# A change to a kernel

A Trainium2 kernel in Tile. Each change is traced through the code before it is run; then its result is given, and at the end why.

## The inputs

From the reference program:

~~~python
D_MODEL = 1024
BATCH = 1
SEQ = 512
DEPTH = 2
HEAD_DIM = 64
FOX_HEADS = 8
NSA_HEADS = 8
NSA_KV_HEADS = 2
NSA_GROUP = NSA_HEADS // NSA_KV_HEADS
CMP_BLOCK = 32
CMP_STRIDE = 16
CMP_HIDDEN = 4 * HEAD_DIM
SEL_BLOCK = 64
SEL_TOPK = 16
WINDOW = 512
Q_BLOCK = 128
ROPE_THETA = 500000.0
ROPE_DIM = HEAD_DIM // 4
D_FF = 4 * D_MODEL
RMS_EPS = 1e-6
FORGET_BIAS_INIT = 3.0
FORCE_SCORE = 1e6
NEG_BIG = -1e30
FOX_W = FOX_HEADS * HEAD_DIM
NSA_W = NSA_HEADS * HEAD_DIM
KV_W = NSA_KV_HEADS * HEAD_DIM
SPLITS = (FOX_W, FOX_W, FOX_W, FOX_HEADS, NSA_W, 6 * KV_W, 3 * NSA_HEADS, D_MODEL, D_MODEL)
D_IN = sum(SPLITS)
kernel_name = 'hybrid_fox_nsa_block'
_drawn_inputs = setup_inputs
def setup_inputs(seed: int = 0) -> dict:
    key = jax.random.key(seed)
    ks = jax.random.split(key, 17)
    f32 = jnp.float32
    nrm = lambda k, shape, fan_in: jax.random.normal(k, shape, f32) * fan_in ** -0.5
    return {
        'x': jax.random.normal(ks[0], (BATCH, SEQ, D_MODEL), f32),
        'norm_mix': 1.0 + 0.02 * jax.random.normal(ks[1], (DEPTH, D_MODEL), f32),
        'w_in': nrm(ks[2], (DEPTH, D_MODEL, D_IN), D_MODEL),
        'b_forget': FORGET_BIAS_INIT + 0.1 * jax.random.normal(ks[3], (DEPTH, FOX_HEADS), f32),
        'cmp_pos': 0.02 * jax.random.normal(ks[4], (DEPTH, 2, CMP_BLOCK, HEAD_DIM), f32),
        'cmp_w1': nrm(ks[5], (DEPTH, 2, CMP_BLOCK * HEAD_DIM, CMP_HIDDEN), CMP_BLOCK * HEAD_DIM),
        'cmp_b1': 0.02 * jax.random.normal(ks[6], (DEPTH, 2, CMP_HIDDEN), f32),
        'cmp_w2': nrm(ks[7], (DEPTH, 2, CMP_HIDDEN, HEAD_DIM), CMP_HIDDEN),
        'cmp_b2': 0.02 * jax.random.normal(ks[8], (DEPTH, 2, HEAD_DIM), f32),
        'w_o_fox': nrm(ks[9], (DEPTH, FOX_W, D_MODEL), FOX_W),
        'w_o_nsa': nrm(ks[10], (DEPTH, NSA_W, D_MODEL), NSA_W),
        'w_out': nrm(ks[11], (DEPTH, D_MODEL, D_MODEL), D_MODEL),
        'norm_mlp': 1.0 + 0.02 * jax.random.normal(ks[12], (DEPTH, D_MODEL), f32),
        'w_up': nrm(ks[13], (DEPTH, D_MODEL, D_FF), D_MODEL),
        'w_down': 0.5 * nrm(ks[14], (DEPTH, D_FF, D_MODEL), D_FF),
        'norm_final': 1.0 + 0.02 * jax.random.normal(ks[15], (D_MODEL,), f32),
    }
def setup_inputs(seed=0):
    import zlib
    import numpy as np
    out = dict(_drawn_inputs(seed))
    spreads = {}
    factors = {'norm_mix': 6.233,
     'b_forget': 3.511,
     'cmp_pos': 8.0,
     'cmp_b1': 8.0,
     'cmp_b2': 7.141,
     'norm_mlp': 3.565,
     'norm_final': 2.855}
    for name, (base, spread) in spreads.items():
        noise = np.random.default_rng([zlib.crc32(name.encode()), seed]).standard_normal(out[name].shape)
        drawn = base * np.exp(spread * noise) if base else spread * noise
        out[name] = __import__('jax').numpy.asarray(drawn.astype(out[name].dtype))
    for name, factor in factors.items():
        out[name] = (out[name] * factor).astype(out[name].dtype)
    return out
~~~

## The kernel

This version passes the check below. Parts that the changes do not touch are left out, as marked.

~~~python
from collections import deque
from contextlib import ExitStack
import numpy as np
import concourse.bacc as bacc
import concourse.bass as bass
import concourse.tile as tile
from concourse import mybir
# ... lines 8 to 13 stand in the diff
L = 2
D = 1024
T = 512
KT = D // 128
NB = T // 128
HD = 64
NEG = -1e30
BIG = 3.0e38
SWAP = [8, 9, 10, 11, 12, 13, 14, 15, 0, 1, 2, 3, 4, 5, 6, 7] + list(range(16, 32))
C_QA, C_KA, C_VA, C_F, C_QB = 0, 512, 1024, 1536, 1544
C_KC, C_VC, C_KS, C_VS, C_KW, C_VW = (2056 + 128 * i for i in range(6))
C_G, C_GA, C_GB = 2824, 2848, 3872
COLS = dict(b1=4, b2k=1, pos_k=16, pos_v=16, w2k=256, w2v=128, bf=8, b2v=64)
OFF, N_SMALL = {}, 0
for _n, _w in COLS.items():
    OFF[_n] = N_SMALL
    N_SMALL += _w
CONST = dict(ident=128, mask=512, cmask=128, rowv=4, ccmp=32, scmp=32)
COFF, N_CONST = {}, 0
for _n, _w in CONST.items():
    COFF[_n] = N_CONST
    N_CONST += _w
def rope_tables(pos):
    inv = np.float32(500000.0) ** (-np.arange(8, dtype=np.float32) / np.float32(8))
    ang = pos.astype(np.float32)[:, None] * inv.astype(np.float32)[None, :]
    cos, sin = np.cos(ang).astype(np.float32), np.sin(ang).astype(np.float32)
    c = np.ones((HD, len(pos)), np.float32)
    s = np.zeros((HD, len(pos)), np.float32)
    c[:8], c[8:16] = cos.T, cos.T
    s[:8], s[8:16] = -sin.T, sin.T
    return np.concatenate([c, c]), np.concatenate([s, s])
def constants():
    t = {}
    p = np.arange(128)
    t["ident"] = np.eye(128, dtype=np.float32)
    m = np.zeros((128, T), np.float32)
    m[:, 384:] = np.where(p[None, :] > p[:, None], NEG, 0.0)
    t["mask"] = m
    q = np.arange(NB)[None, :] * 128 + p[:, None]
    end = np.arange(32) * 16 + 31
    ok = (end[None, None, :] <= q[:, :, None]) & (np.arange(32) < 31)[None, None, :]
    t["cmask"] = np.where(ok, 0.0, NEG).astype(np.float32).reshape(128, 128)
    t["rowv"] = (q >= 31).astype(np.float32)
    cc, cs = rope_tables(np.arange(32) * 16 + 31)
    t["ccmp"], t["scmp"] = cc, cs
    return t
def col_blocks(w):
    k, m = w.shape
    return np.ascontiguousarray(w.reshape(k // 128, 128, m // 128, 128).transpose(2, 1, 0, 3))
def row_chunks(w):
    return np.ascontiguousarray(w.reshape(4, 2, 128, w.shape[1]).transpose(0, 2, 1, 3))
def layout(a):
    d = {}
    d["xT"] = np.ascontiguousarray(a["x"].reshape(T, D).T.reshape(KT, 128, T))
    wb, wva, wg2, wo, wout, wup, wt, w1, small = ([] for _ in range(9))
    for l in range(L):
        w = a["w_in"][l]
        order = []
        for p in range(4):
            order += [C_KA + 128 * p, C_QA + 128 * p]
        order += [C_KC, C_VC, C_KS, C_KW] + [C_QB + 128 * p for p in range(4)]
        order += [C_GA + 128 * m for m in range(8)] + [C_GB + 128 * m for m in range(8)]
        cols = np.concatenate([np.arange(c, c + 128) for c in order])
        wb.append(col_blocks(w[:, cols]))
        wva.append(row_chunks(w[:, C_VA:C_VA + 512]))
        g2 = np.concatenate([w[:, C_VS:C_VS + 128], w[:, C_VW:C_VW + 128],
                             w[:, C_F:C_F + 8], w[:, C_G:C_G + 24]], axis=1)
        wg2.append(row_chunks(g2))
        both = []
        for name in ("w_o_fox", "w_o_nsa"):
            b = col_blocks(a[name][l])
            both.append(b.reshape(4, 2, 128, 4 * 128).transpose(0, 2, 1, 3))
        wo.append(np.stack(both))
        wout.append(col_blocks(a["w_out"][l]))
        wup.append(col_blocks(a["w_up"][l]))
        wd = a["w_down"][l]
        e = wd.reshape(4, 2, 2, 2, 128, 2, 512)
        wt.append(np.stack([e[:, :, :, k, :, d].transpose(0, 1, 3, 2, 4).reshape(4, 2, 128, 1024)
                            for k, d in ((0, 0), (0, 1), (1, 1), (1, 0))], 1))
        w1.append(a["cmp_w1"][l].reshape(2, 8, 2, 128, 256).transpose(0, 1, 3, 2, 4))
# ... lines 94 to 103 left out
        small.append(np.concatenate([s[n] for n in COLS], axis=1))
# ... lines 105 to 115 left out
def run(*gens):
    for g in gens:
        for _ in g:
            pass
class Body:
    def __init__(self, ctx, tc, nc, a):
        self.tc, self.nc, self.a = tc, nc, a
        P = lambda name, bufs, **kw: ctx.enter_context(tc.tile_pool(name=name, bufs=bufs, **kw))
        self.cp = P("cp", 1)
        self.sb = P("sb", 1)
        self.sm = P("sm", 1)
        self.ps = P("ps", 2, space=bass.MemoryType.PSUM)
        self.dp = P("dp", 1, space=bass.MemoryType.DRAM)
    BUFS = dict(raw=2, wh=2, wl=2, uh=8, ul=8, oh=8, ol=8, va=4, kd=2, q2=3, vn=1, e=2, t2=13, tmp=3,
                hl=1, r=1, crs=2, sx=4, small=1, cc=1, s4=8, e0=2, big=1, kcz=1, g4=2)
    MOVED = ("hl", "kd", "q2")
    def t(self, tag, shape, dt=F32, name=None):
        pool = self.sm if tag in self.MOVED else self.sb
        return pool.tile(shape, dt, name=name or tag, tag=tag, bufs=self.BUFS[tag])
    def p(self, tag):
        return self.ps.tile([128, 512], F32, name="ps_" + tag, tag=tag, bufs=2)
    def fetch(self):
        if self.plan and self.plan[0] is not None:
            src, n = self.plan.popleft()
            tag = self.raws.popleft() if self.raws else "raw"
            raw = self.t(tag, [128, 1024], name="raw")
            self.nc.sync.dma_start(raw[:, :n], src)
            self.loaded.append((raw, src, n))
    def convert(self):
# ... lines 145 to 149 left out
        raw, src, n = self.loaded.popleft()
# ... lines 151 to 155 left out
        nc.scalar.copy(h[:, :n], raw[:, :n])
        nc.vector.tensor_tensor(lo[:, :n], raw[:, :n], h[:, :n].bitcast(F32), op=OP.subtract)
        self.split.append((h, lo, src, n))
        self.fetch()
    def weights(self, src, n=1024):
        if not self.split:
            self.convert()
        h, lo, s, m = self.split.popleft()
        assert str(s) == str(src) and m == n, (s, src, n)
# ... lines 165 to 170 left out
    def gemm(self, ps, w, k0, xs, ks=8, start=True, stop=True):
        h, lo = w
        mm = self.nc.tensor.matmul
        for i in range(ks):
            xh, xl = xs[i]
            c = slice((k0 + i) * 128, (k0 + i + 1) * 128)
# ... lines 177 to 184 left out
    def block(self, src, xs, done, tag="mm"):
        w = self.weights(src)
        ps = self.p(tag)
        yield from self.gemm(ps, w, 0, xs)
        done(ps)
    def make_u(self, x, g, k):
        nc = self.nc
        h = self.t("uh", [128, T], F32R)
        lo = self.t("ul", [128, T], F32R)
        nc.scalar.activation(h, x, AF.Copy, scale=g[:, k:k + 1])
        nc.vector.scalar_tensor_tensor(lo, x, g[:, k:k + 1], h.bitcast(F32), op0=OP.mult, op1=OP.subtract)
# ... lines 196 to 215 left out
    def table(self, f, after):
        self.nc.scalar.activation(self.t("s4", [128, 1], name="warm"), after[:, :1], f)
    def rstd(self, acc, tags=("O", "O"), wait=iter(()), exp=True, copy=True):
        nc = self.nc
        n = acc[0].shape[-1] // 128
        ps = self.p(tags[0])
        for b in range(n):
            for i, t in enumerate(acc):
                nc.tensor.matmul(ps[:, 2 * b:2 * b + 2], t[:, b * 128:(b + 1) * 128],
                                 self.ones2, start=i == 0, stop=i == len(acc) - 1)
        v, s, y, z = (self.t("s4", [128, NB], name=k)[:, :n] for k in "vsyz")
        nc.vector.tensor_scalar(v, ps[:, 0:2 * n:2], 1.0 / D, 1e-6, op0=OP.mult, op1=OP.add)
        nc.scalar.activation(s, v, AF.Sqrt)
        if exp:
            self.table(AF.Exp, s)
        nc.vector.reciprocal(y, s)
        nc.vector.tensor_mul(z, y, y)
        nc.vector.scalar_tensor_tensor(z, z, -0.5, v, op0=OP.mult, op1=OP.mult)
        rc = self.t("g4", [128, NB], name="rcol")[:, :n]
# ... lines 235 to 237 left out
        ps = self.p(tags[1])[:, :128 * n]
        for b in range(n):
            nc.tensor.matmul(ps[:, b * 128:(b + 1) * 128], rc[:, b:b + 1].to_broadcast([128, 128]), self.ident,
                             start=True, stop=True)
        if not copy:
            return ps, rc
        R = self.t("r", [128, T], name="R")[:, :128 * n]
        nc.scalar.copy(R, ps)
        return R, rc
    CHUNKS = ((0, 1, 2, 3), (2, 3, 0, 1))
    def token_proj(self, srcs, n, banks, u, chunks):
        mm = self.nc.tensor.matmul
        for c in chunks:
            first = len(srcs[c]) == 2
            parts = []
            for j in range(2):
                if len(u) <= 2 * c + j:
                    self.first_u(u, 2 * c + j)
                if first:
                    h, lo = self.weights(srcs[c][j], n)
                    parts.append((h[:, :n], lo[:, :n]))
            if not first:
                h, lo = self.weights(srcs[c][0], 2 * n)
                if len(srcs[0]) == 2 and c == 1:
                    self.setup()
                parts = [(h[:, j * n:(j + 1) * n], lo[:, j * n:(j + 1) * n]) for j in range(2)]
            for j in range(2):
                uh, ul = u[2 * c + j]
                h, lo = parts[j]
                first, last = c == chunks[0] and j == 0, c == chunks[-1] and j == 1
                for b in range(NB):
                    s = slice(b * 128, (b + 1) * 128)
                    mm(banks[b][:, :n], uh[:, s], h, start=first, stop=False)
                    mm(banks[b][:, :n], uh[:, s], lo, start=False, stop=False)
                    mm(banks[b][:, :n], ul[:, s], h, start=False, stop=last)
                if j == 0:
                    self.ahead()
                yield
    def roped(self, ps):
        nc = self.nc
        sh = self.t("tmp", [128, T])
        nc.vector.stream_shuffle(sh, ps, SWAP)
        o = self.t("tmp", [128, T])
        nc.vector.tensor_mul(o, ps, self.CRS[:, 0])
        nc.vector.tensor_tensor(sh, sh, self.CRS[:, 1], op=OP.mult)
        nc.vector.tensor_tensor(o, o, sh, op=OP.add)
        return o
    def scaled(self, ps):
        o = self.t("tmp", [128, T])
        self.nc.vector.tensor_mul(o, ps, self.R)
        return o
    def hilo(self, x, scale, hl=None):
        nc = self.nc
        if hl is None:
            h, lo = (self.t("sx", [128, T], F32R, name="qs") for _ in range(2))
        else:
            h, lo = hl[:, 0], hl[:, 1]
        nc.scalar.activation(h, x, AF.Copy, scale=scale)
        nc.vector.scalar_tensor_tensor(lo, x, scale, h.bitcast(F32), op0=OP.mult, op1=OP.subtract)
        return h, lo
    def k_pair(self, x, fox=None, branch=None):
        hl = self.t("hl", [128, 2, T], F32R)
        self.hilo(x, 1.0, hl)
        if branch == 1:
            for e in range(2):
                for f in range(2):
                    self.nc.gpsimd.dma_start(self.kk[f * 64:(f + 1) * 64, :, e, 1].bitcast(F32),
                                             hl[e * 64:(e + 1) * 64, :, :128].bitcast(F32))
        kd = self.t("kd", [128, 2, 2, T], F32R)
        for e in range(2):
            for f in range(2):
                (self.nc.gpsimd if branch == 1 else self.nc.sync).dma_start(
                    kd[f * 64:(f + 1) * 64, e].bitcast(F32), hl[e * 64:(e + 1) * 64].bitcast(F32))
            if fox is not None:
                h = 2 * fox + e
                for f in range(2):
                    self.nc.sync.dma_start(kd[64 + f:65 + f, e, 1].rearrange("p (b t) -> p b t", b=NB).bitcast(F32),
                                           self.CC[32 * f + h:32 * f + h + 25:8].bitcast(F32))
        if branch == 0:
            for e in range(2):
                self.nc.gpsimd.tensor_copy(self.kk[:, :, e, 0], kd[:, e, :, :128].bitcast(F32))
        return kd
    def q_pair(self, x, fox=False):
        hl = self.hilo(x, 0.125, self.t("hl", [128, 2, T], F32R) if fox else None)
        q2 = self.t("q2", [128, 2, T], F32R)
        for e in range(2):
            for f in range(2):
                self.nc.sync.dma_start(q2[f * 64:(f + 1) * 64, e].bitcast(F32),
                                         hl[f][e * 64:(e + 1) * 64].bitcast(F32))
        if not fox:
            self.qs.append(hl)
            return q2
        qx = []
        for e in range(2):
            t = self.t(("oh", "ol")[e], [128, T], F32R, name="qx")
            self.nc.gpsimd.memset(t[64:128].bitcast(F32), 0.0)
            self.nc.gpsimd.memset(t[64:66].bitcast(F32), 1.0)
# ... lines 335 to 355 stand in the diff
            qs = q[:, i * 128:(i + 1) * 128]
            keys = k[:, :, :w]
            nc.tensor.matmul(ps[:, :w], qs, keys[:, 0], start=True, stop=False)
# ... lines 359 to 394 stand in the diff
        if u.get("first", True):
            u["O"][0] = self.p("O")
        O = u["O"][0]
# ... lines 398 to 404 stand in the diff
                nc.tensor.matmul(O[:, T - n:], v, pt[g][f][:, o:o + n],
                                 start=first and b == 0 and f == 0, stop=last and b == 3 and f == 1)
            yield
        if "after" in u:
            u["after"]()
    def out_half(self, O, o, e):
        nc = self.nc
        t = self.t("tmp", [128, T])
        s, f = slice(64 * e, 64 * e + 64), slice(64 * (1 - e), 64 * (1 - e) + 64)
        nc.scalar.copy(t[s], O[f])
        nc.vector.tensor_add(o[s], O[s], t[s])
    def out_pair(self, o):
        nc = self.nc
        h = self.t("oh", [128, T], F32R)
        lo = self.t("ol", [128, T], F32R)
        nc.scalar.copy(h, o)
        nc.vector.tensor_sub(lo, o, h.bitcast(F32))
        return h, lo
    def attend(self, units, fill, rate, lead):
        n = len(units)
        owed = 0.0
        for _ in range(lead):
            next(fill)
        for t in range(n + 2):
            gens = []
            if t < n:
                while not units[t]["ready"]():
# ... lines 432 to 438 stand in the diff
                for g in list(gens):
                    try:
                        next(g)
                    except StopIteration:
                        gens.remove(g)
                owed += rate
                while owed >= 1.0:
                    owed -= 1.0
                    next(fill, None)
        run(fill)
    def softmax_part(self, e, ps, sums):
        nc = self.nc
        mx = self.t("s4", [128, 1], name="mx")
        with self.tc.high_priority(20):
            nc.vector.tensor_tensor_reduce(e, ps, self.mask[:, T - e.shape[-1]:], -1.0, BIG, OP.add, OP.min, mx)
            nc.scalar.activation(e, e, AF.Exp, bias=mx, scale=-1.0, accum_out=sums)
    def pair_rows(self, P):
        A = P["kind"] == 0
        if A:
            E = [self.t("e", [128, 1280], name="E") for _ in range(2)]
            return [[E[e][:, 64 * i * (i + 1):64 * (i + 1) * (i + 2)] for i in range(NB)] for e in range(2)]
        one, two, three = (self.t("t2", [128, T], name="E") for _ in range(3))
        both = self.t("hl", [128, 2, T], name="E")
        return [[P["first"][0], one[:, :256], two[:, :384], three],
                [P["first"][1], one[:, 256:], both[:, 0, :384], both[:, 1]]]
    def pair_scores(self, P):
        nc = self.nc
        mate = P.get("mate")
        if "sums" not in P:
            P["sums"] = self.t("s4", [128, 8], name="sm")
        if mate is not None:
            mate["sums"] = self.t("s4", [128, 8], name="sm")
            mate["first"] = [None, None]
        r = self.t("s4", [128, 8], name="rr").rearrange("p (e i) -> p e i", e=2)
        sums = P["sums"].rearrange("p (e i) -> p e i", e=2)
        E = P["E"] = self.pair_rows(P)
        for i in range(NB):
            n = 128 * (i + 1)
            for e in range(2):
                if i == 0 and mate is None:
                    continue
                q = P["q"](e)[:, i * 128:(i + 1) * 128]
                keys = P["kk"]() if i == 0 else P["k"]()[:, :, :n]
                ps = self.p("S")
                w = max(n, 256)
                for f in range(2):
                    nc.tensor.matmul(ps[:, :w], q, keys[:, f], start=f == 0, stop=f == 1)
                self.softmax_part(E[e][i], ps[:, :n], P["sums"][:, 4 * e + i:4 * e + i + 1])
                if i == 0:
                    mate["first"][e] = self.t("e0", [128, 128])
                    self.softmax_part(mate["first"][e], ps[:, 128:256], mate["sums"][:, 4 * e:4 * e + 1])
                if i % 2 == 0 or e == 0:
                    yield
            if i % 2 == 1:
                two = slice(i - 1, i + 1)
                nc.vector.reciprocal(r[:, :, two], sums[:, :, two])
                nc.vector.tensor_mul(r[:, :, two], r[:, :, two], P["gate"](two))
                for j in (i - 1, i):
                    for e in range(2):
                        x, f = E[e][j], r[:, e, j:j + 1]
                        if j:
                            nc.vector.tensor_scalar(x, x, f, None, op0=OP.mult)
                        else:
                            nc.scalar.activation(x, x, AF.Copy, scale=f)
                yield
    GROUPS = tuple(tuple((e, i, b) for e, i, b in g) for g in (
        ((0, 0, 0), (0, 1, 0), (1, 0, 0), (1, 1, 0)), ((0, 2, 0), (0, 3, 0), (1, 2, 0), (1, 3, 0)),
        ((0, 1, 1), (1, 1, 1), (0, 3, 3), (1, 3, 3)), ((0, 2, 1), (0, 3, 1), (1, 2, 1), (1, 3, 1)),
        ((0, 2, 2), (0, 3, 2), (1, 2, 2), (1, 3, 2))))
    def pair_transposes(self, P):
        nc = self.nc
        E = P["E"]
        P["pt"] = []
        for g in self.GROUPS:
            ps = self.p("PT")
            for j, (e, i, b) in enumerate(g):
                nc.tensor.transpose(ps[:, j * 128:(j + 1) * 128], E[e][i][:, b * 128:(b + 1) * 128], self.ident)
            h = self.t("t2", [128, T], F32R, name="pth")
            lo = self.t("t2", [128, T], F32R, name="ptl")
            nc.scalar.copy(h, ps)
            nc.vector.tensor_sub(lo, ps, h.bitcast(F32))
            P["pt"].append((h, lo))
            yield
    def pair_values(self, P):
        O = P["O"]
        first = P["kind"] == 0
        def product(o, b, hl, new=False):
            for f, x in enumerate(hl):
                self.nc.tensor.matmul(o, P["v"](b), x, start=new and f == 0, stop=not first and f == 1,
# ... lines 528 to 532 left out
        product(X, 0, P["pt"][0], first)
        yield
        product(Y, 0, P["pt"][1], first)
        yield
        for w, (o, b) in enumerate(((X, 1), (Y, 3))):
            product(parts(o)[:, :, 128:], b, [x[:, 256 * w:256 * w + 256].rearrange("p (e q) -> p e q", e=2)
                                              for x in P["pt"][2]])
            if w == 0 and not first:
                P["after"](0)
        yield
        product(Y, 1, P["pt"][3])
        yield
        product(Y, 2, P["pt"][4])
        if not first:
            P["after"](1)
    def attend_pairs(self, pairs, fill, rate, lead):
# ... lines 549 to 552 left out
        for t in range(n + 1):
            plan = []
            if t < n:
                while not pairs[t]["ready"]():
                    next(fill)
                plan.append((self.pair_scores(pairs[t]), (2, 2, 2, 2) if pairs[t]["kind"] == 0 else (1, 2, 1, 2)))
            if t:
                plan.append((self.pair_transposes(pairs[t - 1]), (1, 2, 2, 0)))
                plan.append((self.pair_values(pairs[t - 1]), (0, 1, 2, 2)))
# ... lines 562 to 574 left out
    def compress(self, kc, vc, small, l):
        nc, a = self.nc, self.a
        A = []
        for x, pos in ((kc, "pos_k"), (vc, "pos_v")):
            t = [self.t("t2", [128, 8, 2, 32], name="ca") for _ in range(2)]
            v = x.rearrange("p (n j r) -> p r j n", j=8, r=2)
            for half in range(2):
# ... lines 582 to 584 left out
                for h in range(2):
                    for r in range(2):
                        copy = nc.scalar.copy if r else nc.vector.tensor_copy
                        copy(t[half][r * 64:(r + 1) * 64, :, h, :31], v[h * 64:(h + 1) * 64, r, :, half:half + 31])
                yield
            A.append(t)
        hp = self.p("O")
        loaded = deque()
        def load(c):
            for i in range(2 if c < 8 else 0):
                raw = self.t(("oh", "ol")[i], [128, T], name="w1")
                nc.sync.dma_start(raw, a["w1"][l, i, c].rearrange("p j m -> p (j m)"))
                loaded.append(raw)
        load(0)
        load(1)
        for c in range(0, 8, 2):
# ... lines 601 to 611 left out
            with self.tc.high_priority(60):
# ... lines 613 to 619 left out
        nc.scalar.copy(h, hp[:, :256])
        pt = self.p("S")
        for c in range(2):
            nc.tensor.transpose(pt[:, c * 128:(c + 1) * 128], h[:, c * 128:(c + 1) * 128], self.ident)
        bias = self.t("s4", [128, 4], name="bias")
        nc.vector.tensor_add(bias, pt[:, 31:256:64], small[:, OFF["b1"]:OFF["b1"] + 4])
        g = self.t("tmp", [128, 4, 64], name="g")
        nc.vector.tensor_add(g, pt[:, :256].rearrange("p (c n) -> p c n", c=4),
                             bias[:, :, None].to_broadcast([128, 4, 64]))
# ... lines 629 to 632 left out
        nc.scalar.activation(x3, x3, AF.Tanh, scale=float(np.sqrt(2.0 / np.pi)))
# ... lines 634 to 642 left out
        ps = self.p("S")
# ... lines 644 to 652 left out
        nc.scalar.activation(k, ps[:, :64], AF.Identity, bias=small[:, OFF["b2k"]:OFF["b2k"] + 1], scale=0.5)
# ... lines 654 to 660 left out
        for e in range(2):
            s, c = slice(64 * e, 64 * e + 64), slice(64 + 32 * e, 96 + 32 * e)
            nc.scalar.copy(self.kcz[s, :, 0, c], k2[s])
# ... lines 664 to 668 left out
        for k in range(4):
            s = slice(32 * k, 32 * k + 32)
            z = self.vz[s, :, k % 2]
            nc.scalar.copy(z[:, :, :64], v[s])
            nc.gpsimd.tensor_sub(z[:, :, 64:], v[s], z[:, :, :64].bitcast(F32))
    def cmp_probs(self, hk):
# ... lines 675 to 683 left out
        nc.scalar.copy(s, sc)
        pt = self.p("PT")
        for b in range(NB):
            sl = slice(b * 128, (b + 1) * 128)
            nc.tensor.transpose(pt[:, sl], s[:, sl], self.ident)
        x = self.t("tmp", [128, T])
        cm = self.const("cmask").rearrange("p (b n) -> p b n", b=NB)[:, :, None, :].to_broadcast([128, NB, 4, 32])
        nc.vector.tensor_add(x.rearrange("p (b r n) -> p b r n", b=NB, r=4),
                             pt.rearrange("p (b r n) -> p b r n", b=NB, r=4), cm)
# ... lines 693 to 698 left out
        nc.scalar.activation(x, x, AF.Exp)
# ... lines 700 to 703 left out
        nc.vector.reciprocal(z, z)
        gt = self.gates[:, :, 0, 4 * hk:4 * hk + 4]
        nc.vector.tensor_mul(z.rearrange("p (b r) -> p b r", b=NB), z.rearrange("p (b r) -> p b r", b=NB), gt)
        nc.vector.tensor_mul(x3, x3, z[:, :, None].to_broadcast([128, 16, 32]))
        yield
        pt = self.p("PT")
        for b in range(NB):
            sl = slice(b * 128, (b + 1) * 128)
            nc.tensor.transpose(pt[:, sl], x[:, sl], self.ident)
        self.pc[hk] = []
        for f in range(2):
            c = self.t("t2", [128, T], F32R, name="cp")
            s, o = (slice(64 * e, 64 * e + 64) for e in (f, 1 - f))
            nc.scalar.copy(c[s], pt[s])
            nc.vector.tensor_sub(c[o], pt[s], c[s].bitcast(F32))
            self.pc[hk].append(c)
# ... lines 720 to 723 left out
    def setup(self):
# ... lines 725 to 728 left out
        self.ident = self.const("ident")
        self.mask = self.const("mask")
# ... lines 731 to 735 left out
    def forget(self, z):
# ... lines 737 to 740 left out
        p, before = wide[:, 0, :32], wide[:, 1, :32]
        nc.vector.scalar_tensor_tensor(e, z, -1.0, z, op0=OP.mult, op1=OP.min)
        nc.scalar.activation(e, e, AF.Exp)
        nc.vector.tensor_scalar(s, e, 2.0, None, op0=OP.add)
        nc.vector.reciprocal(s, s)
# ... lines 746 to 752 left out
        nc.vector.scalar_tensor_tensor(p, p, 2.0, m, op0=OP.mult, op1=OP.subtract)
        tri = self.t("tmp", [128, 128], name="tri")
        nc.vector.scalar_tensor_tensor(tri, self.mask[:, 384:], 1.0 / NEG, self.ident, op0=OP.mult, op1=OP.add)
# ... lines 756 to 758 left out
        ps = self.p("S")[:, :128]
        nc.tensor.matmul(ps, wide[:, 1], self.ones2[:, :1].to_broadcast([128, 128]), start=True, stop=False)
        nc.tensor.matmul(ps, wide[:, 0], tri, start=False, stop=True)
        nc.scalar.copy(self.CC[0:32], ps[:32])
# ... lines 763 to 766 left out
    def turn_tag(self):
        self.turn += 1
        return ("mm", "S", "PT", "O")[self.turn % 4]
# ... lines 770 to 791 left out
        yield from ((wo[1][m], 1024) for m in range(4))
        yield from ((flat(a["wout"][l, m]), 1024) for m in self.OUT)
        yield None
    def layer(self, l, u):
        nc, a = self.nc, self.a
        wb = a["wb"][l].rearrange("m p k c -> m p (k c)")
        va = [self.p(t) for t in ("PT", "S", "PT", "O" if l else "S")]
        src = [[a["wva"][l, c].rearrange("p j m -> p (j m)")] for c in range(4)]
        if l == 0:
            src[0] = [a["wva"][l, 0][:, j] for j in range(2)]
        g = self.token_proj(src, 512, va, u, self.CHUNKS[l])
# ... lines 803 to 815 left out
        for b in range(NB):
            v = self.t("va", [128, 8, 128], F32R, name="vf")
            pv = va[b].rearrange("p (h d) -> p h d", h=8)
            nc.scalar.activation(v[:, :, :64], pv, AF.Copy, scale=rc[:, b:b + 1])
            nc.vector.scalar_tensor_tensor(v[:, :, 64:], pv, rc[:, b:b + 1], v[:, :, :64].bitcast(F32),
                                           op0=OP.mult, op1=OP.subtract)
            VF.append(v)
        run(g)
        VN = self.t("vn", [128, NB, 4, 128], F32R)
        z = self.t("z", [128, NB, 8])
        th = self.t("th", [128, NB, 24])
        rch = self.t("s4", [128, NB], name="rch")
        nc.vector.tensor_scalar(rch, rc, 0.5, None, op0=OP.mult)
        for b in range(NB):
# ... lines 830 to 833 left out
            nc.scalar.activation(th[:, b], g2[b][:, 264:288], AF.Tanh, scale=rch[:, b:b + 1])
            nc.scalar.activation(VN[:, b, :, :64], pv, AF.Copy, scale=r)
            nc.vector.scalar_tensor_tensor(VN[:, b, :, 64:], pv, r, VN[:, b, :, :64].bitcast(F32),
                                           op0=OP.mult, op1=OP.subtract)
        self.gates = gt = self.t("gates", [128, NB, 3, 8])
        nc.vector.tensor_scalar(gt, th.rearrange("p b (h c) -> p b c h", c=3), 0.5, 0.5, op0=OP.mult, op1=OP.add)
        for b in range(NB):
# ... lines 841 to 881 left out
        run(fox_proj(0, ("PT", "PT")))
# ... lines 883 to 885 left out
        def nsa_pairs(p):
            hk, f = divmod(p, 2)
            O = []
            def after(side):
                ps, q = O[side], slice(256 * side, 256 * side + 256)
# ... lines 891 to 897 left out
                for e in range(2):
                    s, x, c = slice(64 * e, 64 * e + 64), slice(64 * (1 - e), 64 * (1 - e) + 64), slice(256 * e, 256 * e + 256)
                    nc.scalar.copy(t[s], ps[x, c])
# ... lines 901 to 916 left out
        def gate_tanh(ps, tag="tmp"):
            s = self.t(tag, [128, T], name="gate")
            nc.vector.tensor_mul(s, ps, R)
            nc.scalar.activation(s, s, AF.Tanh, scale=0.5)
# ... lines 921 to 941 left out
        def mix():
# ... lines 943 to 945 left out
            nc.scalar.activation(h, y, AF.Copy, scale=0.5)
            nc.vector.scalar_tensor_tensor(lo, y, 0.5, h.bitcast(F32), op0=OP.mult, op1=OP.subtract)
            mixed.append((h, lo))
# ... lines 949 to 959 left out
        x = [self.t("t2", [128, T], name="x") for _ in range(KT)]
# ... lines 961 to 964 left out
    def mlp(self, l, x, mixed, gm):
        nc, a = self.nc, self.a
        S = Pairs(self, l, x, gm)
# ... lines 968 to 976 left out
        for j, m in enumerate(self.OUT):
            ps = self.bank()
            w = self.weights(a["wout"][l, m].rearrange("p k c -> p (k c)"))
            for i, _ in enumerate(self.gemm(ps, w, 0, mixed)):
# ... lines 981 to 986 left out
            if j % 2 == 0:
                work.append(self.first(pairs[j // 2], 3))
            else:
                work.append(pairs[j // 2])
# ... lines 991 to 997 left out
        for c in range(4):
# ... lines 999 to 1001 left out
            S.down(self.handover if l + 1 < L and c == 3 else None)
# ... lines 1003 to 1010 left out
        todo = deque(order)
        def reload():
            m = todo.popleft()
            xn[m] = self.t("t2", [128, T], name="x")
            nc.gpsimd.dma_start(xn[m], self.xr[m])
        def rest(m):
            lo = self.t("ul", [128, T], F32R)
            nc.vector.scalar_tensor_tensor(lo, xn[m], self.gain[:, 16 * l + 16 + m:16 * l + 17 + m],
                                           u_next[m][0].bitcast(F32), op0=OP.mult, op1=OP.subtract)
            u_next[m].append(lo)
        for _ in range(5):
            reload()
        for i, m in enumerate(order):
            ps = self.p(("PT", "S", "PT", "O", "mm", "O", "mm", "S")[i])
            for t in range(NB):
                nc.tensor.matmul(ps[:, t * 128:(t + 1) * 128], S.o[t][m // 4][:, m % 4 * 128:(m % 4 + 1) * 128],
                                 self.ident, is_transpose=True, start=t == 0, stop=t == NB - 1, skip_group_check=True)
            nc.vector.tensor_add(xn[m], xn[m], ps)
            upper = self.t("uh", [128, T], F32R)
            nc.scalar.activation(upper, xn[m], AF.Copy, scale=self.gain[:, 16 * l + 16 + m:16 * l + 17 + m])
# ... lines 1031 to 1064 left out
    def first_u(self, u, k):
        x = self.t("t2", [128, T], name="x")
        self.nc.sync.dma_start(x, self.a["xT"][k])
        u.append(self.make_u(x, self.gain[:, :8], k))
        self.acc = self.sumsq(x, self.acc, k == KT - 1, True)
    def go(self):
# ... lines 1071 to 1077 left out
        ps = self.p("PT")
        for _ in range(self.WARM):
            nc.tensor.matmul(ps[:, :128], ones, ones, start=True, stop=True)
        warm = self.t("s4", [128, 1], name="warm")
        nc.scalar.activation(warm, ones[:, :1], AF.Exp)
# ... lines 1083 to 1091 left out
class Pairs:
# ... lines 1093 to 1095 left out
    def __init__(self, body, l, x, gm):
        self.b, self.nc, self.l, self.x, self.gm = body, body.nc, l, x, gm
        self.raw, self.ops, self.src = {}, {}, []
# ... lines 1099 to 1103 left out
        self.o = [[None, None] for _ in range(NB)]
        wup = body.a["wup"][l]
        flat = lambda m: wup[m].rearrange("p k c -> p (k c)")
        for c in range(4):
            self.downs[len(self.src) + 4] = Down(c)
            for g in range(4 * c, 4 * c + 4):
                self.src.append((flat(2 * g + 1), flat(2 * g)))
            self.src += [None, None]
    def prepare(self):
# ... lines 1113 to 1124 left out
        def scaled(i):
            t = b.t("t2", [128, T], name="bs")
            A.activation(t, self.x[i], AF.Copy, scale=self.gm[:, i:i + 1])
            return t[:, :256], t[:, 256:]
        def pair(p):
            b11, b12 = scaled(p)
            A.copy(h11[:, p], b11)
            yield
            t12, t34 = (b.t("t2", [128, 2, 256], name="ts") for _ in range(2))
            V.tensor_tensor(t12[:, 0], b12, b11, op=OP.subtract)
            V.tensor_tensor(l11[:, p], b11, f(h11[:, p]), op=OP.subtract)
            A.copy(t12h[:, 0, p], t12[:, 0])
            yield
            V.tensor_tensor(t12l[:, 0, p], t12[:, 0], f(t12h[:, 0, p]), op=OP.subtract)
            yield
            b21, b22 = scaled(p + 4)
            A.copy(h21[:, p], b21)
            yield
            V.tensor_tensor(t12[:, 1], b22, t12[:, 0], op=OP.subtract)
            A.copy(t12h[:, 1, p], t12[:, 1])
            V.tensor_tensor(l21[:, p], b21, f(h21[:, p]), op=OP.subtract)
            yield
            V.tensor_tensor(t12l[:, 1, p], t12[:, 1], f(t12h[:, 1, p]), op=OP.subtract)
            V.tensor_tensor(t34[:, 0], b12, b22, op=OP.subtract)
            A.activation(h22[:, p], b22, AF.Copy, scale=-1.0)
            yield
            V.tensor_tensor(t34[:, 1], b21, t12[:, 1], op=OP.subtract)
            A.copy(t34h[:, :, p], t34)
            yield
            V.tensor_tensor(t3l[:, p], t34[:, 0], f(t34h[:, 0, p]), op=OP.subtract)
            V.scalar_tensor_tensor(l22[:, p], b22, -1.0, f(h22[:, p]), op0=OP.mult, op1=OP.subtract)
            yield
            V.tensor_tensor(t4l[:, p], t34[:, 1], f(t34h[:, 1, p]), op=OP.subtract)
# ... lines 1158 to 1166 left out
    def norm(self, acc):
        b, nc = self.b, self.nc
        V, A = nc.vector, nc.scalar
        v, s, y, z = (b.t("s4", [128, NB], name=k) for k in "vsyz")
        rc = b.t("g4", [128, NB], name="rcol")
        self.rc2 = b.t("g4", [128, 2 * NB], name="rc2")
        def sums():
            ps = b.p("PT")
            for t in range(NB):
                nc.tensor.matmul(ps[:, 2 * t:2 * t + 2], acc[0][:, t * 128:(t + 1) * 128], b.ones2, start=True, stop=True)
            self.mean = ps[:, 0:2 * NB:2]
# ... lines 1178 to 1180 left out
        def first():
            V.reciprocal(y, s)
            V.tensor_mul(z, y, y)
            V.scalar_tensor_tensor(z, z, -0.5, v, op0=OP.mult, op1=OP.mult)
        def second():
            V.scalar_tensor_tensor(rc, z, 1.5, y, op0=OP.add, op1=OP.mult)
            V.tensor_mul(self.rc2[:, :NB], rc, rc)
            V.tensor_scalar(self.rc2[:, NB:], self.rc2[:, :NB], -1.0, None, op0=OP.mult)
# ... lines 1189 to 1192 left out
    def combos(self, d, p):
# ... lines 1194 to 1199 left out
        b11, b12, b21, b22 = (c[:, i, s] for i in range(2) for s in (slice(0, 256), slice(256, T)))
        q = b.t(("wh", "wl")[p % 2], [128, 4, 256], F32R, name="k_q")
        z = pair("t2")
        h13, h24 = pair("oh"), pair("oh")
        l13, l24 = pair("ol"), pair("ol")
        for i, hl in enumerate(((q[:, 0], q[:, 2]), (h13[:, 0], l13[:, 0]), (h24[:, 0], l24[:, 0]),
# ... lines 1206 to 1208 left out
        sub = lambda o, x, y: V.tensor_tensor(o, x, y, op=OP.subtract)
# ... lines 1210 to 1215 left out
        return dict(t13=t13_, t24=t24_,
                    hq=lambda: A.copy(q[:, :2], c[:, :, :256]),
                    h13=lambda: A.copy(h13, t13), h24=lambda: A.copy(h24, t24),
                    hz=lambda: A.activation(z[:, 0], b22, AF.Copy, scale=-1.0),
                    ql=lambda: sub(q[:, 2:], c[:, :, :256], f(q[:, :2])),
                    l13=lambda: sub(l13, t13, f(h13)), l24=lambda: sub(l24, t24, f(h24)),
                    lz=lambda: V.scalar_tensor_tensor(z[:, 1], b22, -1.0, f(z[:, 0]), op0=OP.mult, op1=OP.subtract))
    def side(self, k, name):
        job = self.jobs.get(k, {}).pop(name, None)
# ... lines 1225 to 1230 left out
    def unit_at(self, k):
        return k < len(self.src) and self.src[k] is not None
    def down_at(self, k):
        return self.downs.get(k)
    def load(self, k):
        if k >= len(self.src):
# ... lines 1237 to 1239 left out
        if self.src[k] is not None:
            self.raw[k] = []
            for r in self.src[k]:
                t = b.t(tag, [128, 1024], name="raw")
                self.nc.sync.dma_start(t, r)
                self.raw[k].append(t)
# ... lines 1246 to 1248 left out
        for i in range(2):
            t = b.t(tag, [128, 1024], name="raw")
            self.nc.sync.dma_start(t, self.rows(d, 0 if first else 1, i))
            (d.tops if first else d.mids).append(t)
# ... lines 1253 to 1257 left out
    def sum(self, k, i):
        if self.unit_at(k):
            a11, _, a21, a22 = self.blocks(k)
            s = self.sums.setdefault(k, {})
            o = s[i] = self.b.t("sx", [128, 512])
# ... lines 1263 to 1267 left out
    def source(self, k, i):
        a11, a12, _, a22 = self.blocks(k)
        s = self.sums.get(k, {})
        return (a11, s.get(1), s.get(2), a22, a11, a12, s.get(2))[i]
    def cast(self, k, i):
# ... lines 1273 to 1275 left out
        elif self.unit_at(k) and i not in ops:
            h, lo = self.entry()
            self.nc.scalar.copy(h, self.source(k, i))
# ... lines 1279 to 1281 left out
    def rest(self, k, i):
        if self.down_at(k):
            self.remain(self.down_at(k))
        elif self.unit_at(k) and (k, i) not in self.rested:
            self.rested.add((k, i))
            h, lo = self.ops[k][i]
            self.nc.vector.tensor_tensor(lo, self.source(k, i), h.bitcast(F32), op=OP.subtract)
# ... lines 1289 to 1309 left out
    def product(self, ps, k, i, xs, new):
        h, lo = self.ops[k][i]
# ... lines 1312 to 1314 left out
        for p in range(n):
            c = slice(p * 128, (p + 1) * 128)
# ... lines 1317 to 1320 left out
    def up(self, job, *args):
# ... lines 1322 to 1326 left out
        cast, rest, after = self.cast, self.rest, self.after
# ... lines 1328 to 1330 left out
        def product(ps, i, new=False):
# ... lines 1332 to 1342 left out
        A.activation(q, a, AF.Copy, scale=-1.0)
# ... lines 1344 to 1360 left out
        A.activation(y, q, AF.Copy, scale=-1.0)
# ... lines 1362 to 1369 left out
        A.copy(z, d)
# ... lines 1371 to 1376 left out
        A.copy(r, q)
# ... lines 1378 to 1382 left out
        V.tensor_tensor(c[:, 1, 256:], y, d, op=OP.subtract)
# ... lines 1384 to 1395 left out
    def stream(self, d):
        i, p = [(i, p) for i in (3, 5) for p in range(4)][d.streamed]
        d.streamed += 1
        t = d.streams[i, p] = self.b.t("sx", [128, 512])
# ... lines 1400 to 1404 left out
    def part(self, d):
        i, p = self.ORDER[len(d.entries)]
        h, lo = self.entry()
        self.nc.scalar.copy(h, self.operand(d, i, p))
        d.entries.append((h, lo))
    def remain(self, d):
        i, p = self.ORDER[d.remained]
        h, lo = d.entries[d.remained]
        d.remained += 1
        self.nc.vector.tensor_tensor(lo, self.operand(d, i, p), h.bitcast(F32), op=OP.subtract)
    def matrix(self, d, j, ps, new, only=(0, 1), cols=slice(0, 512)):
        i, p = self.ORDER[j]
        wh, wl = (w[:, cols] for w in d.entries[j])
        xh, xl = d.xs[i][p]
        for t in only:
            s = slice(t * 128, t * 128 + 128)
            for f, (a, m) in enumerate(((xh, wh), (xh, wl), (xl, wh))):
                self.nc.tensor.matmul(ps[t][:, cols], a[:, s], m, start=new and f == 0, stop=f == 2,
                                      skip_group_check=True)
    def into(self, ps, row, side, sign, cols=slice(0, 512)):
        s = self.staged.pop((row, side), None)
        k = row + (NB if sign < 0 else 0)
        if self.o[row][side] is None:
            o = self.o[row][side] = self.b.t("t2", [128, T], name="o")
            if s is None:
                self.nc.vector.tensor_scalar(o, ps, self.rc2[:, k:k + 1], None, op0=OP.mult)
                return
        o = self.o[row][side][:, cols]
        self.nc.vector.scalar_tensor_tensor(o, ps[:, cols], self.rc2[:, k:k + 1], o if s is None else s,
                                            op0=OP.mult, op1=OP.add)
    def turn(self, half, side):
        b, nc = self.b, self.nc
        ps = [b.p("PT"), b.p("O")]
        for t in range(2):
            tok = slice(half * 256 + t * 128, half * 256 + t * 128 + 128)
            for j in range(4):
                nc.tensor.matmul(ps[t][:, j * 128:(j + 1) * 128], self.x[4 * side + j][:, tok], b.ident,
                                 is_transpose=True, start=j == 0, stop=j == 3, skip_group_check=True)
        self.turned = ps, half, side
    def settle(self):
        ps, half, side = self.turned
        tile = self.b.t("crs", [128, 2, T], name="xt") if half == 0 else None
        for t in range(2):
            row = 2 * half + t
            if half == 0:
                o = self.staged[row, side] = tile[:, t]
            else:
                o = self.o[row][side] = self.b.t("t2", [128, T], name="o")
            self.nc.scalar.copy(o, ps[t])
# ... lines 1454 to 1456 left out
    TAGS = (("mm", "S"), ("PT", "O"), ("mm", "S"), ("PT", "O"))
# ... lines 1458 to 1461 left out
    def down(self, more=None):
# ... lines 1463 to 1512 left out
        for j in range(22 if last else len(order)):
# ... lines 1514 to 1518 left out
            t = turns.get(j)
# ... lines 1520 to 1535 left out
    def finish(self, d, bank, evac):
# ... lines 1537 to 1540 left out
        one, two, three, base, mean, s, r, q, rc, more = (few[:, 16 * i:16 * i + 4] for i in range(10))
        first, second = slice(0, 256), slice(256, 512)
        def square(t, side, sums, cols=slice(0, 512)):
            o = b.t("tmp", [128, T], name="sq")[:, cols]
            A.activation(o, self.o[t][side][:, cols], AF.Square, accum_out=sums[:, t:t + 1])
# ... lines 1546 to 1549 left out
        def root(sums, below, ts):
            A.activation(s[:, ts], sums[:, ts], AF.Sqrt, bias=below[:, ts], scale=1.0 / D)
        def factor(ts):
            V.reciprocal(r[:, ts], s[:, ts])
# ... lines 1554 to 1556 left out
        def factor1(t):
            ts = slice(t, t + 1)
            V.reciprocal(r[:, ts], s[:, ts])
# ... lines 1560 to 1563 left out
        def scale(engine, t, side):
            x, f = self.o[t][side], rc[:, t:t + 1]
            if engine is A:
                A.activation(x, x, AF.Copy, scale=f)
            else:
                V.scalar_tensor_tensor(x, x, f, gain[:, 512 * side:512 * side + 512], op0=OP.mult, op1=OP.mult)
        def products(js, ps, t, cols=slice(0, 512), new=False):
# ... lines 1571 to 1574 left out
        A.activation(gain, gain, AF.Copy, scale=-0.5)
        while d.remained < 28:
            self.remain(d)
        P = bank(5)[0]
# ... lines 1579 to 1583 left out
        self.matrix(d, 22, P, False)
        self.matrix(d, 23, P, False)
        evac("Aa")
        square(0, 0, two)
# ... lines 1588 to 1591 left out
        square(1, 0, two)
        self.into(D2[1], 3, 0, -1, second)
        weigh(V, 1, 1)
        both, row2, row3 = slice(0, 2), slice(2, 3), slice(3, 4)
        add(mean, two, base, both)
        A.activation(s[:, both], mean[:, both], AF.Sqrt)
        evac("D2a")
        square(2, 0, two)
        root(two, base, row2)
        factor(both)
        scale(V, 0, 0)
        store(0, 0)
        scale(A, 0, 1)
# ... lines 1605 to 1608 left out
        square(3, 0, two, first)
        add(mean, two, base, row2)
        factor1(2)
        add(more, two, base, row3)
# ... lines 1613 to 1615 left out
        scale(V, 1, 0)
        store(1, 0)
        scale(A, 1, 1)
# ... lines 1619 to 1621 left out
        scale(A, 3, 1)
        store(3, 1, A)
        scale(V, 3, 0)
        store(3, 0)
        scale(A, 2, 1)
        store(2, 1, A)
        scale(V, 2, 0)
# ... lines 1629 to 1635 left out
def chain(*gens):
    for g in gens:
# ... lines 1638 to 1644 left out
    live = [a, b]
# ... lines 1646 to 1653 left out
def build(arrays):
# ... lines 1655 to 1657 left out
    a["y"] = nc.dram_tensor("y", (NB, 128, D), F32, kind="ExternalOutput").ap()
# ... lines 1659 to 1666 left out
~~~

## The check

Each version is built for the chip and then run in the instruction-level simulator with its race detector on. The run must end, and the outputs must be finite and agree with the reference within bounds. A version can fail by a data race, a semaphore race, a deadlock, NaN or inf, wrong values, a read of memory that it has not written, or a refusal by the build. The simulator fills memory that was never written with NaN and refuses most reads of bytes that still belong to an earlier tile. Tile gives a tile its slot at its first write; tiles of one tag take their slots in the order in which the code first writes them, while other ready work may be reordered; a deadlock over slots is found when the kernel is built.

## Change 1, to the kernel above

~~~diff
--- before.py
+++ after.py
@@ -8,6 +8,7 @@
 from concourse.bass_utils import run_bass_kernel_spmd
 F32 = mybir.dt.float32
 F32R = mybir.dt.float32r
+F16 = mybir.dt.float16
 AF = mybir.ActivationFunctionType
 OP = mybir.AluOpType
 AX = mybir.AxisListType
@@ -335,21 +336,15 @@
             self.nc.sync.dma_start(t[:64].bitcast(F32), hl[0][e * 64:(e + 1) * 64].bitcast(F32))
             qx.append(t)
         return q2, qx
+    UP = 2.0 ** 15
     def scores(self, u):
         nc = self.nc
         q, k = u["q"](), u["k"]()
-        E = self.t("e", [128, 1280], name="E")
-        sm = u.get("sm")
-        if sm is None:
-            sm = self.t("s4", [128, NB], name="sm")
-        u["E"] = u.get("E", [])
-        def probs(e, ps, sm, i):
-            n = 128 * (i + 1)
-            mx = self.t("s4", [128, 1], name="mx")
-            with self.tc.high_priority(20):
-                nc.vector.tensor_tensor_reduce(e, ps, self.mask[:, T - n:], -1.0, BIG, OP.add, OP.min, mx)
-                nc.scalar.activation(e, e, AF.Exp, bias=mx, scale=-1.0, accum_out=sm[:, i:i + 1])
-        for i in range(len(u["E"]), NB):
+        P = u["P"] = self.t("e", [128, 20, 128], F16, name="P")
+        sm = self.t("s4", [128, NB], name="sm")
+        r = self.t("s4", [128, NB], name="rr")
+        E = []
+        for i in range(NB):
             n = 128 * (i + 1)
             w = max(n, 256)
             ps = self.p("S")
@@ -359,36 +354,44 @@
             if "qx" in u:
                 qs = u["qx"]()[:, i * 128:(i + 1) * 128]
             nc.tensor.matmul(ps[:, :w], qs, keys[:, 1], start=False, stop=True)
-            e = E[:, 64 * i * (i + 1):64 * (i + 1) * (i + 2)]
-            probs(e, ps[:, :n], sm, i)
-            u["E"].append(e)
-            yield
-        r = self.t("s4", [128, NB], name="rr")
-        nc.vector.reciprocal(r, sm)
-        for i in range(NB):
-            e = u["E"][i]
-            if i > 0:
-                nc.vector.tensor_scalar(e, e, r[:, i:i + 1], None, op0=OP.mult)
-            else:
-                nc.scalar.activation(e, e, AF.Copy, scale=r[:, i:i + 1])
+            e = self.t("t2", [128, T], name="E")[:, :n]
+            self.softmax_part(e, ps[:, :n], sm[:, i:i + 1])
+            E.append(e)
+            if i % 2:
+                yield
+                two = slice(i - 1, i + 1)
+                nc.vector.reciprocal(r[:, two], sm[:, two])
+                nc.vector.tensor_scalar(r[:, two], r[:, two], self.UP, None, op0=OP.mult)
+                for j in (i - 1, i):
+                    h, lo = (self.row(P, j)[:, :, f] for f in range(2))
+                    e = E[j].rearrange("p (b k) -> p b k", k=128)
+                    nc.scalar.activation(h, e, AF.Copy, scale=r[:, j:j + 1])
+                    nc.vector.scalar_tensor_tensor(lo, e, r[:, j:j + 1], h, op0=OP.mult, op1=OP.subtract)
+                    self.turned(u, j)
+            yield
+    def row(self, P, i):
+        o = 6 * i - 6 if i else 4
+        return P[:, o:o + 2 * i + 2].rearrange("p (b f) k -> p b f k", f=2)
+    def turned(self, u, i):
+        if i == 0:
+            u["PT"] = self.t("e", [128, 20, 128], F16, name="PT")
+        o = 6 * i - 6 if i else 4
+        s = slice(o, o + 2 * i + 2)
+        self.nc.sync.dma_start(u["PT"][:, s], u["P"][:, s].rearrange("p g k -> p (g k)"), transpose=True)
     def transposes(self, u):
-        nc = self.nc
-        E = u["E"]
+        nc, PT, down = self.nc, u["PT"], 1.0 / self.UP
         u["pt"] = []
-        for g in range(3):
-            ps = self.p("PT")
-            if g < 2:
-                todo = [(i, g) for i in range(g, NB)]
-            else:
-                todo = [(3, 3), (2, 2), (3, 2)]
-            for j, (i, b) in enumerate(todo):
-                nc.tensor.transpose(ps[:, j * 128:(j + 1) * 128], E[i][:, b * 128:(b + 1) * 128], self.ident)
-            n = 128 * len(todo)
-            h = self.t("t2", [128, T], F32R, name="pth")
-            lo = self.t("t2", [128, T], F32R, name="ptl")
-            nc.scalar.copy(h[:, :n], ps[:, :n])
-            nc.vector.tensor_sub(lo[:, :n], ps[:, :n], h[:, :n].bitcast(F32))
-            u["pt"].append((h, lo))
+        for o, n in ((0, 3), (2, 3), (10, 2)):
+            h, lo = (self.t("t2", [128, 4, 128], F32R, name=k) for k in ("pth", "ptl"))
+            c = slice(1, 4) if o == 0 else slice(0, n)
+            src = [PT[:, o + f:o + f + 6 * n - 5:6] for f in range(2)]
+            nc.scalar.activation(h[:, c], src[0], AF.Copy, scale=down)
+            nc.vector.tensor_scalar(lo[:, c], src[1], down, None, op0=OP.mult)
+            if n == 3:
+                b, k = (0, 4) if o == 0 else (3, 18)
+                for f, t in enumerate((h, lo)):
+                    nc.gpsimd.tensor_scalar(t[:, b], PT[:, k + f], down, None, op0=OP.mult)
+            u["pt"].append([t.rearrange("p b q -> p (b q)") for t in (h, lo)])
             yield
     def values(self, u):
         nc = self.nc
@@ -398,7 +401,7 @@
         first = u.get("first", True)
         pt = u["pt"]
         last = u.get("last", True)
-        todo = [(0, 0, 0, 512), (1, 1, 0, 384), (2, 2, 128, 256), (3, 2, 0, 128)]
+        todo = [(0, 0, 0, 512), (1, 1, 0, 384), (2, 2, 0, 256), (3, 1, 384, 128)]
         for b, g, o, n in todo:
             v = u["v"](b)
             for f in range(2):
@@ -432,7 +435,7 @@
                     next(fill)
                 gens.append(self.scores(units[t]))
             if 1 <= t <= n:
-                gens.append(self.transposes(units[t - 1]))
+                gens.insert(0, self.transposes(units[t - 1]))
             if t >= 2:
                 gens.append(self.values(units[t - 2]))
             while gens:
~~~

### Trace

**Step 1. Hunks.**
- Header: adds `F16 = mybir.dt.float16`.
- `scores`: tag `e` now holds `P` [128, 20, 128] F16. Raw rows `E` move to tag `t2`, and `sm`, `rr`, `mx` stay on `s4`. The row softmax is delegated to `softmax_part`. Scaled high and low halves are written to `P`.
- New `row` and `turned`: block index `o`, a second `e` tile `PT`, and a transposing DMA on `nc.sync`.
- `transposes`: no PE and no PSUM tag `PT`. ScalarE, VectorE and GpSimd convert `PT` into `pth`/`ptl` (tag `t2`, F32R).
- `values`: groups and offsets for blocks 2 and 3 change.
- `attend`: `gens.insert(0, ...)` puts `transposes` ahead of `scores`.

**Step 2. Block layout.** `o = 6 * i - 6 if i else 4` gives row 0 blocks 4..5, row 1 0..3, row 2 6..11, row 3 12..19. That is 20 blocks with no overlap. In `row`, `(b f)` puts block b, half f at o+2b+f. Slot bytes are 20·128·2 = 5120 against 1280·4 = 5120 before, so `e` does not grow.

**Step 3. Do the strided reads pick the right blocks?** `src = [PT[:, o + f:o + f + 6 * n - 5:6] ...]`.
- (0,3), f=0: 0:13:6 gives 0, 6, 12, which are b=0 of rows 1, 2, 3. They go to `h[:, 1:4]`, and `PT[:, 4]` (row 0) goes to `h[:, 0]`.
- (2,3): 2, 8, 14, b=1 of rows 1, 2, 3, into columns 0..383. `PT[:, 18]` (row 3, b=3) goes to slot 3, columns 384..511.
- (10,2): 10, 16, b=2 of rows 2 and 3, columns 0..255.
- f=1 shifts each by one: 1, 7, 13; 3, 9, 15; 11, 17; and 5, 19.

`values` reads (0,0,0,512), (1,1,0,384), (2,2,0,256), (3,1,384,128) and targets `O[:, T - n:]`. Block 3 belongs to query row 3 only, width 128; block 2 to rows 2 and 3. All agree, and the unwritten half of group 2 is never read.

**Step 4. Is `P` complete before its DMA?** For j the two writes cover `row(P, j)` with f=0 and f=1, exactly the slice `turned` sends. The reciprocal at i=1 uses `sm[:, 0:2]`, at i=3 `sm[:, 2:4]`, each written by `accum_out` earlier. `softmax_part` takes `self.mask[:, T - e.shape[-1]:]`, and `e` has width n, so the mask is the same as in the removed `probs`. Tile derives these dependencies from the accesses.

**Step 5. Numbers.** Exp is at most 1 and the sum at least 1, so a probability times 2^15 is at most 32768, below fp16's 65504. The low half keeps the rounding remainder; even if fp16 subnormals were flushed, the loss near 2^-14/2^15 = 2^-29 is tiny. `down` is a power of two, so undoing it is exact. NaN or overflow has no source here.

**Step 6. Operand rules.** GpSimd touches `PT[:, k + f]` and `t[:, b]`, both SBUF, so its ban on PSUM is not met. Mixed fp16 and fp32 inputs to `scalar_tensor_tensor` stay inside VectorE's fp32 compute. The matmul still receives F32R tiles, flattened to [128, 512].

**Step 7. The transposing DMA.** `self.nc.sync.dma_start(u["PT"][:, s], u["P"][:, s]... , transpose=True)`. The Trainium skill's DMA page asks for HWDGE, an SBUF destination, a 2-byte dtype, partitions in multiples of 16 and 32-byte alignment: sync, SBUF, F16, 128, and offsets in multiples of 256 bytes satisfy each. Source [128, 256 to 1024] and destination [128, 2 to 8, 128] must be taken as one 128x128 transpose per block. The skill does not state how a 3-D destination is interpreted, so a refusal or another block order stays a residual risk. Two transposing streams in flight can corrupt each other; every printed one is on sync, and Tile serializes different streams.

**Step 8. Slots of `e` (2).** First-write order is P0, PT0, P1, PT1. P1 needs P0's DMAs done. PT1 needs the readers of PT0, the three groups of `transposes(u0)`. With `insert(0)`, rounds 1, 2, 3 run group 0, 1, 2 first, while `scores(u1)` does i=0 in round 1, i=1 in round 2, and the conversion with `turned(u, 0)` in round 3. All PT0 reads precede PT1's first write in code. At the end `pair_rows` needs two `e` tiles, and the last P and PT are read out by then.

**Step 9. Slots of `t2` (13): can E close a cycle?** In a middle step, `pt` of t-2 holds 6. Group 0 makes 8, E0 9, b=0 releases 2 (7). Group 1 makes 9, E1 10; b=1 releases nothing, since group 1 is also read by b=3. Group 2 makes 12. Conversion frees E0 and E1 (10), b=2 leaves 8. E2 makes 9, b=3 leaves 7, E3 makes 8, and conversion returns to 6.

The fill may hold 4 more (the `ca` tiles). Then at E1 the count is 14 against 13. Does that block for ever? The `values` matmuls for t-2 write only `O` and read existing tiles, so b=1..3 can go while E1 waits, freeing four slots. E1, then group 2, then the conversion follow. E0 waits for E1's sum, but nothing that frees E1's slot waits for E0. This is a stall, not a cycle. The full fill order is partly left out.

**Step 10. Small tags and pace.** `s4` carries `sm`, `rr` and short-lived `mx`, as before in number. `scores` now yields 6 times instead of 4, so a step has 7 rounds instead of 5 and `fill` advances faster. The loop uses `next(fill, None)`, and units still wait on `ready()`. Running ahead can delay a `kd` or `q2` writer until its reader goes, and the printed readers do not need that later writer.

**Step 11. Names.** `turned` is also set as an attribute in `Pairs`, a separate class, so it does not shadow the new method of `Body`. The old `u.get("sm")` and `u.get("E")` entries are ignored and rows are recomputed from i=0; whether a left-out line supplies them cannot be seen, but recomputation would still be complete.

**Step 12. Weighing.** No printed line yields a certain fault. The riskiest access is the 3-D transposing DMA into `PT`; it meets the constraints listed in step 7, while whether its 3-D destination is accepted, and in which block order, rests on the builder. Next comes slot pressure on `t2`, closed by `values` needing no new `t2` tile. The forecast is a pass, with refusal by the build or a deadlock as the alternatives.

Verdict before the run: it passes the check (chance of passing: 68 in 100).

### Result

The version passed the check. It also gave the right result on a Trainium2 chip.

## Why change 1 passed

A near version deadlocked:

~~~text
DeadlockException: Deadlock detected!
Tile ps_S_1763 (needed by I-1764, InstMatmult from kernel.py::353) is waiting for a slot of tag 'S' of pool 'ps' (bufs=2); all of that tag's slots are held by ps_S_1722, ps_S_1747.
Tile qs_1714 (needed by I-1716, InstTensorScalarPtr from kernel.py::297) is waiting for a slot of tag 'sx' of pool 'sb' (bufs=4); all of that tag's slots are held by E_1701, qs_1643, qs_1644, qs_1713.
Tile kd_1567 (needed by I-1568, InstDMACopy from kernel.py::310) is waiting for a slot of tag 'kd' (without tag= or offset=, a tile's tag is its name) of pool 'sm' (bufs=2); all of that tag's slots are held by kd_1242, kd_1497.
[cut]
~~~

From that version to this one:

~~~diff
--- before.py
+++ after.py
@@ -355,5 +355,5 @@
                 qs = u["qx"]()[:, i * 128:(i + 1) * 128]
             nc.tensor.matmul(ps[:, :w], qs, keys[:, 1], start=False, stop=True)
-            e = self.t("sx", [128, T], name="E")[:, :n]
+            e = self.t("t2", [128, T], name="E")[:, :n]
             self.softmax_part(e, ps[:, :n], sm[:, i:i + 1])
             E.append(e)
@@ -436,5 +436,5 @@
                 gens.append(self.scores(units[t]))
             if 1 <= t <= n:
-                gens.append(self.transposes(units[t - 1]))
+                gens.insert(0, self.transposes(units[t - 1]))
             if t >= 2:
                 gens.append(self.values(units[t - 2]))
~~~

Each unit holds its raw rows `E` until a row pair is converted: row 0's tile stays taken until row 1's sum exists, because `nc.vector.reciprocal(r[:, two], sm[:, two])` covers both rows. If row 1's tile cannot get a slot, row 0's is never freed. The line that keeps this right is `e = self.t("t2", [128, T], name="E")[:, :n]`.

The near version took `E` from `sx`, which has 4 slots. `hilo` takes two `sx` tiles named `qs` in a call without `hl`, and `q_pair` keeps a non-fox pair with `self.qs.append(hl)`. The message shows the four slots held by E_1701, qs_1643, qs_1644 and qs_1713, with qs_1714 waiting.

Tiles of one tag are first written in code order (a rule given with the check), so an `E` written after qs_1714 waits behind it. Likely E_1701 is row 2 waiting for such a row, and ps_S_1722 and ps_S_1747 are score banks whose softmax has no `E` to write; the message does not name those pairs. Who later frees the kept `qs` tiles is in left-out lines.

In `t2`, with 13 slots, `E` no longer competes with the `qs` tiles. `values` takes no new `t2` tile, so its matmuls can return `pth`/`ptl` slots. The other line that differs, `gens.insert(0, self.transposes(units[t - 1]))`, concerns the order of step 8; the printed part of the message names no tile of tag `e`, so this run does not show whether that line was also needed.

The trace in hindsight. The forecast was right. Step 9 decided it: it asked whether `E` closes a slot cycle, and its counts recount correctly: 6, 8, 9, 7, 9, 10, 12, 10, 8, 9, 7, 8, 6. Step 9 is incomplete: it weighs slots held, but not a fill tile standing between the two `E` tiles of a row pair in first-write order, which is where qs_1714 likely stood in the near version. Its "may hold 4 more" is an estimate resting on left-out fill lines. Step 7's open doubt, the block order of the transposing DMA with a 3-D destination, is settled for this kernel by the check and by the right result on the chip. Step 8's end of the `e` tag also rested partly on left-out lines; the build found no deadlock.

To carry over. When a change moves tiles that must be held in pairs to another pool tag, list the other tiles of that tag, how long they are kept, and whether one can be first written between the two of a pair.
